# Transposes of the X columns and of the retention queries and keys regrouped into back-to-back pairs inside the GEMM streams, with a second PSUM bank for the retention transposes

A Trainium2 kernel in raw Bass, reviewed for correctness before it was run.

## The reference

~~~python
import jax, jax.numpy as jnp
from jax import lax
import numpy as np
D_MODEL = 2048
BATCH = 1
SEQ = 512
DEPTH = 2
DEC_BATCH = 8
DEC_SEQ = 8
PAST_LEN = 2048
PAGE_SIZE = 128
A_HEADS = 16
A_KV_HEADS = 2
A_GROUP = A_HEADS // A_KV_HEADS
A_HEAD_DIM = 64
A_WIDTH = A_HEADS * A_HEAD_DIM
A_KV_WIDTH = A_KV_HEADS * A_HEAD_DIM
WINDOW = 128
CHUNK = 128
B_GROUPS = 4
B_WIDTH = D_MODEL - A_WIDTH
B_GROUP_DIM = B_WIDTH // B_GROUPS
EVEN_IN = 2 * A_WIDTH + 2 * A_KV_WIDTH + 3 * B_WIDTH
EVEN_OUT = A_WIDTH + B_WIDTH
R_HEADS = 8
R_KEY_DIM = D_MODEL // R_HEADS
R_VAL_DIM = 2 * R_KEY_DIM
R_K_WIDTH = R_HEADS * R_KEY_DIM
R_V_WIDTH = R_HEADS * R_VAL_DIM
R_CHUNK = 128
RET_IN = 2 * R_K_WIDTH + 2 * R_V_WIDTH
MEM_LEN = 256
X_HEADS = 4
X_HEAD_DIM = 128
X_WIDTH = X_HEADS * X_HEAD_DIM
N_ATTN_LAYERS = (DEPTH + 1) // 2
N_RET_LAYERS = DEPTH // 2
EPS = 1e-6
NEG_INF = -1e30
F32 = jnp.float32
kernel_name = 'hybrid_swa_gmlp_retention_step'
def rmsnorm(x, g):
    x32 = x.astype(F32)
    y = x32 * lax.rsqrt(jnp.mean(x32 * x32, axis=-1, keepdims=True) + EPS)
    return (y * g.astype(F32)).astype(x.dtype)
def standardize(x):
    x32 = x.astype(F32)
    xc = x32 - jnp.mean(x32, axis=-1, keepdims=True)
    return xc * lax.rsqrt(jnp.mean(xc * xc, axis=-1, keepdims=True) + EPS)
def alibi_slopes():
    return jnp.exp2(-8.0 * (jnp.arange(A_HEADS, dtype=F32) + 1.0) / A_HEADS)
def retention_log_decay():
    return jnp.log1p(-jnp.exp2(-5.0 - jnp.arange(R_HEADS, dtype=F32)))
def sink_window_attention(q, k, v, q_pos, k_pos, sinks):
    s = jnp.einsum('bnqkgd,bnskd->bnkgqs', q.astype(F32), k.astype(F32)) * (A_HEAD_DIM ** -0.5)
    dist = q_pos[:, :, None] - k_pos[:, None, :]
    valid = (dist >= 0) & (dist < WINDOW) & (k_pos[:, None, :] >= 0)
    slopes = alibi_slopes().reshape(A_KV_HEADS, A_GROUP)[None, None, :, :, None, None]
    s = jnp.where(valid[None, :, None, None], s - slopes * dist.astype(F32)[None, :, None, None], NEG_INF)
    sink = sinks.astype(F32).reshape(A_KV_HEADS, A_GROUP)[None, None, :, :, None, None]
    m = jnp.maximum(jnp.max(s, axis=-1, keepdims=True), sink)
    p = jnp.exp(s - m)
    denom = jnp.sum(p, axis=-1, keepdims=True) + jnp.exp(sink - m)
    return jnp.einsum('bnkgqs,bnskd->bnqkgd', p / denom, v.astype(F32))
def spatial_gate(u, v, w_s, b_s):
    tc = v.shape[2]
    causal = jnp.tril(jnp.ones((tc, tc), dtype=bool))
    ws = jnp.where(causal[None], w_s[:, :tc, :tc].astype(F32), 0.0)
    mixed = jnp.einsum('gij,bnjgc->bnigc', ws, v.astype(F32)) + b_s[:, :tc].astype(F32).T[:, :, None]
    return u.astype(F32) * mixed
def split_even(z):
    sizes = (A_WIDTH, A_KV_WIDTH, A_KV_WIDTH, A_WIDTH, B_WIDTH, B_WIDTH, B_WIDTH)
    idx = [int(i) for i in np.cumsum(sizes)[:-1]]
    return jnp.split(z, idx, axis=-1)
def even_output(x, a, ga, bo, gb, w_out):
    mixed = jnp.concatenate([jax.nn.silu(ga.astype(F32)) * a, jax.nn.silu(gb.astype(F32)) * bo], axis=-1)
    return x + mixed.astype(x.dtype) @ w_out
def shift_band(t):
    prev = jnp.concatenate([jnp.zeros_like(t[:, :1]), t[:, :-1]], axis=1)
    return jnp.concatenate([prev, t], axis=2)
def even_layer_prompt(x, g_mix, w_in, sinks, w_s, b_s, lnv_g, lnv_b, w_out):
    bsz, seq, _ = x.shape
    q, k, v, ga, u, vb, gb = split_even(rmsnorm(x, g_mix) @ w_in)
    nb = seq // WINDOW
    k = k.reshape(bsz, seq, A_KV_HEADS, A_HEAD_DIM)
    v = v.reshape(bsz, seq, A_KV_HEADS, A_HEAD_DIM)
    kb = shift_band(k.reshape(bsz, nb, WINDOW, A_KV_HEADS, A_HEAD_DIM))
    vbk = shift_band(v.reshape(bsz, nb, WINDOW, A_KV_HEADS, A_HEAD_DIM))
    pos = jnp.arange(seq, dtype=jnp.int32).reshape(nb, WINDOW)
    k_pos = jnp.concatenate([pos - WINDOW, pos], axis=1)
    qb = q.reshape(bsz, nb, WINDOW, A_KV_HEADS, A_GROUP, A_HEAD_DIM)
    a = sink_window_attention(qb, kb, vbk, pos, k_pos, sinks).reshape(bsz, seq, A_WIDTH)
    vn = standardize(vb) * lnv_g.astype(F32) + lnv_b.astype(F32)
    gshape = (bsz, seq // CHUNK, CHUNK, B_GROUPS, B_GROUP_DIM)
    bo = spatial_gate(u.reshape(gshape), vn.reshape(gshape), w_s, b_s).reshape(bsz, seq, B_WIDTH)
    return even_output(x, a, ga, bo, gb, w_out), k[:, -WINDOW:], v[:, -WINDOW:]
def even_layer_sample(x, win_k, win_v, g_mix, w_in, sinks, w_s, b_s, lnv_g, lnv_b, w_out):
    bsz, t, _ = x.shape
    q, k, v, ga, u, vb, gb = split_even(rmsnorm(x, g_mix) @ w_in)
    kk = jnp.concatenate([win_k.astype(x.dtype), k.reshape(bsz, t, A_KV_HEADS, A_HEAD_DIM)], axis=1)
    vv = jnp.concatenate([win_v.astype(x.dtype), v.reshape(bsz, t, A_KV_HEADS, A_HEAD_DIM)], axis=1)
    q_pos = (PAST_LEN + jnp.arange(t, dtype=jnp.int32))[None]
    k_pos = (PAST_LEN - WINDOW + jnp.arange(WINDOW + t, dtype=jnp.int32))[None]
    qb = q.reshape(bsz, 1, t, A_KV_HEADS, A_GROUP, A_HEAD_DIM)
    a = sink_window_attention(qb, kk[:, None], vv[:, None], q_pos, k_pos, sinks).reshape(bsz, t, A_WIDTH)
    vn = standardize(vb) * lnv_g.astype(F32) + lnv_b.astype(F32)
    gshape = (bsz, 1, t, B_GROUPS, B_GROUP_DIM)
    bo = spatial_gate(u.reshape(gshape), vn.reshape(gshape), w_s, b_s).reshape(bsz, t, B_WIDTH)
    y = even_output(x, a, ga, bo, gb, w_out)
    return y, kk[:, -WINDOW:], vv[:, -WINDOW:], vn.astype(x.dtype)
def retention_chunk(state, q, k, v, log_g):
    t = q.shape[1]
    i = jnp.arange(t, dtype=F32)
    rel = i[:, None] - i[None, :]
    decay = jnp.where(rel[None] >= 0, jnp.exp(jnp.maximum(rel, 0.0)[None] * log_g[:, None, None]), 0.0)
    scores = jnp.einsum('bthd,bshd->bhts', q, k) * decay[None]
    inner = jnp.einsum('bhts,bshe->bthe', scores, v)
    q_decay = jnp.exp((i[:, None] + 1.0) * log_g[None, :])
    cross = jnp.einsum('bthd,bhde->bthe', q * q_decay[None, :, :, None], state)
    k_decay = jnp.exp((t - 1.0 - i)[:, None] * log_g[None, :])
    new_state = jnp.exp(t * log_g)[None, :, None, None] * state + jnp.einsum('bshd,bshe->bhde', k * k_decay[None, :, :, None], v)
    return new_state, inner + cross
def split_ret(z, bsz, t):
    q, k, v, g = jnp.split(z, [R_K_WIDTH, 2 * R_K_WIDTH, 2 * R_K_WIDTH + R_V_WIDTH], axis=-1)
    q = q.reshape(bsz, t, R_HEADS, R_KEY_DIM).astype(F32)
    k = k.reshape(bsz, t, R_HEADS, R_KEY_DIM).astype(F32) * (R_KEY_DIM ** -0.5)
    v = v.reshape(bsz, t, R_HEADS, R_VAL_DIM).astype(F32)
    return q, k, v, g
def ret_output(x, o, g, w_out):
    bsz, t = x.shape[0], x.shape[1]
    on = standardize(o).reshape(bsz, t, R_V_WIDTH)
    return x + (jax.nn.silu(g.astype(F32)) * on).astype(x.dtype) @ w_out
def odd_layer_prompt(x, g_mix, w_in, w_out):
    bsz, seq, _ = x.shape
    q, k, v, g = split_ret(rmsnorm(x, g_mix) @ w_in, bsz, seq)
    log_g = retention_log_decay()
    nc = seq // R_CHUNK
    def to_chunks(a):
        return a.reshape(bsz, nc, R_CHUNK, a.shape[2], a.shape[3]).swapaxes(0, 1)
    def step(state, qkv):
        qc, kc, vc = qkv
        return retention_chunk(state, qc, kc, vc, log_g)
    state0 = jnp.zeros((bsz, R_HEADS, R_KEY_DIM, R_VAL_DIM), F32)
    state, o = lax.scan(step, state0, (to_chunks(q), to_chunks(k), to_chunks(v)))
    o = o.swapaxes(0, 1).reshape(bsz, seq, R_HEADS, R_VAL_DIM)
    return ret_output(x, o, g, w_out), state.astype(x.dtype)
def odd_layer_sample(x, state, g_mix, w_in, w_out):
    bsz, t, _ = x.shape
    q, k, v, g = split_ret(rmsnorm(x, g_mix) @ w_in, bsz, t)
    new_state, o = retention_chunk(state.astype(F32), q, k, v, retention_log_decay())
    return ret_output(x, o, g, w_out), new_state.astype(state.dtype)
def memory_kv(mem, g_mem, w_k, w_v):
    bsz, m, _ = mem.shape
    h = rmsnorm(mem, g_mem)
    return (h @ w_k).reshape(bsz, m, X_HEADS, X_HEAD_DIM), (h @ w_v).reshape(bsz, m, X_HEADS, X_HEAD_DIM)
def cross_attend(x, g, w_q, w_o, mem_k, mem_v):
    bsz, t, _ = x.shape
    q = (rmsnorm(x, g) @ w_q).reshape(bsz, t, X_HEADS, X_HEAD_DIM)
    s = jnp.einsum('bthd,bmhd->bhtm', q.astype(F32), mem_k.astype(F32)) * (X_HEAD_DIM ** -0.5)
    p = jax.nn.softmax(s, axis=-1)
    o = jnp.einsum('bhtm,bmhd->bthd', p, mem_v.astype(F32)).reshape(bsz, t, X_WIDTH)
    return x + o.astype(x.dtype) @ w_o
def setup_inputs(seed: int = 0) -> dict:
    key = jax.random.key(seed)
    ks = iter(jax.random.split(key, 32))
    def nrm(shape, scale):
        return scale * jax.random.normal(next(ks), shape, F32)
    na, nr = N_ATTN_LAYERS, N_RET_LAYERS
    return {
        'x_prompt': nrm((BATCH, SEQ, D_MODEL), 1.0),
        'x_sample': nrm((DEC_BATCH, DEC_SEQ, D_MODEL), 1.0),
        'cache_win_k': nrm((na, DEC_BATCH, WINDOW, A_KV_HEADS, A_HEAD_DIM), 1.0),
        'cache_win_v': nrm((na, DEC_BATCH, WINDOW, A_KV_HEADS, A_HEAD_DIM), 1.0),
        'state_ret': nrm((nr, DEC_BATCH, R_HEADS, R_KEY_DIM, R_VAL_DIM), 0.3),
        'cache_mem_k': nrm((DEPTH, DEC_BATCH, MEM_LEN, X_HEADS, X_HEAD_DIM), 1.0),
        'cache_mem_v': nrm((DEPTH, DEC_BATCH, MEM_LEN, X_HEADS, X_HEAD_DIM), 1.0),
        'mem_prompt': nrm((BATCH, MEM_LEN, D_MODEL), 1.0),
        'norm_mix': 1.0 + nrm((DEPTH, D_MODEL), 0.02),
        'w_in_even': nrm((na, D_MODEL, EVEN_IN), D_MODEL ** -0.5),
        'attn_sinks': nrm((na, A_HEADS), 1.0),
        'w_spatial': nrm((na, B_GROUPS, CHUNK, CHUNK), CHUNK ** -0.5),
        'b_spatial': 1.0 + nrm((na, B_GROUPS, CHUNK), 0.1),
        'norm_v_g': 1.0 + nrm((na, B_WIDTH), 0.02),
        'norm_v_b': nrm((na, B_WIDTH), 0.02),
        'w_out_even': nrm((na, EVEN_OUT, D_MODEL), EVEN_OUT ** -0.5),
        'w_in_ret': nrm((nr, D_MODEL, RET_IN), D_MODEL ** -0.5),
        'w_out_ret': nrm((nr, R_V_WIDTH, D_MODEL), R_V_WIDTH ** -0.5),
        'norm_cross': 1.0 + nrm((DEPTH, D_MODEL), 0.02),
        'norm_mem': 1.0 + nrm((DEPTH, D_MODEL), 0.02),
        'w_xq': nrm((DEPTH, D_MODEL, X_WIDTH), D_MODEL ** -0.5),
        'w_xk': nrm((DEPTH, D_MODEL, X_WIDTH), D_MODEL ** -0.5),
        'w_xv': nrm((DEPTH, D_MODEL, X_WIDTH), D_MODEL ** -0.5),
        'w_xo': nrm((DEPTH, X_WIDTH, D_MODEL), X_WIDTH ** -0.5),
        'norm_final': 1.0 + nrm((D_MODEL,), 0.02),
    }
def reference(x_prompt, x_sample, cache_win_k, cache_win_v, state_ret, cache_mem_k, cache_mem_v, mem_prompt,
              norm_mix, w_in_even, attn_sinks, w_spatial, b_spatial, norm_v_g, norm_v_b, w_out_even,
              w_in_ret, w_out_ret, norm_cross, norm_mem, w_xq, w_xk, w_xv, w_xo, norm_final):
    xp, xs = x_prompt, x_sample
    wkp, wvp, rsp, mkp, mvp = [], [], [], [], []
    wks, wvs, rss, cvs = [], [], [], []
    for layer in range(DEPTH):
        i = layer // 2
        if layer % 2 == 0:
            params = (norm_mix[layer], w_in_even[i], attn_sinks[i], w_spatial[i], b_spatial[i],
                      norm_v_g[i], norm_v_b[i], w_out_even[i])
            xp, kp, vp = even_layer_prompt(xp, *params)
            xs, ksn, vsn, cv = even_layer_sample(xs, cache_win_k[i], cache_win_v[i], *params)
            wkp.append(kp)
            wvp.append(vp)
            wks.append(ksn)
            wvs.append(vsn)
            cvs.append(cv)
        else:
            xp, sp = odd_layer_prompt(xp, norm_mix[layer], w_in_ret[i], w_out_ret[i])
            xs, ss = odd_layer_sample(xs, state_ret[i], norm_mix[layer], w_in_ret[i], w_out_ret[i])
            rsp.append(sp)
            rss.append(ss)
        mk, mv = memory_kv(mem_prompt, norm_mem[layer], w_xk[layer], w_xv[layer])
        mkp.append(mk)
        mvp.append(mv)
        xp = cross_attend(xp, norm_cross[layer], w_xq[layer], w_xo[layer], mk, mv)
        xs = cross_attend(xs, norm_cross[layer], w_xq[layer], w_xo[layer], cache_mem_k[layer], cache_mem_v[layer])
    y_prompt = rmsnorm(xp, norm_final)
    y_sample = rmsnorm(xs, norm_final)
    return (y_prompt, y_sample,
            jnp.stack(wkp), jnp.stack(wvp), jnp.stack(rsp), jnp.stack(mkp), jnp.stack(mvp),
            jnp.stack(wks), jnp.stack(wvs), jnp.stack(rss), jnp.stack(cvs))
_drawn_inputs = setup_inputs
def setup_inputs(seed=0):
    import zlib
    import numpy as np
    out = dict(_drawn_inputs(seed))
    spreads = {}
    factors = {'norm_v_g': 2.741,
     'norm_v_b': 2.874,
     'norm_cross': 8.0,
     'norm_mem': 2.803,
     'norm_final': 2.838}
    for name, (base, spread) in spreads.items():
        noise = np.random.default_rng([zlib.crc32(name.encode()), seed]).standard_normal(out[name].shape)
        drawn = base * np.exp(spread * noise) if base else spread * noise
        out[name] = __import__('jax').numpy.asarray(drawn.astype(out[name].dtype))
    for name, factor in factors.items():
        out[name] = (out[name] * factor).astype(out[name].dtype)
    return out
~~~

## The kernel before

This version passed the check below.

Parts that the change does not touch are left out, as marked.

~~~python
from contextlib import ExitStack
import numpy as np
import concourse.bass as bass
from concourse import mybir
F32 = mybir.dt.float32
F32R = mybir.dt.float32r
ALU = mybir.AluOpType
ACT = mybir.ActivationFunctionType
AXX = mybir.AxisListType.X
P = 128
D = 2048
KT = D // P
SEQ = 512
DEC_B, DEC_T = 8, 8
NS = DEC_B * DEC_T
NT = SEQ // P
AH, AD, AG = 16, 64, 8
AW = AH * AD
WIN = 128
BW = D - AW
BG = 4
EVEN_IN = 2 * AW + 2 * 128 + 3 * BW
RH, RK, RV = 8, 256, 512
XH, XD, MEM = 4, 128, 256
XW = XH * XD
EPS = 1e-6
CW = 512
GK = 2
GPC = KT // GK
RING = 4
PT = NT + 1
HB = NS // 2
MASKED = -1e33
CONSTS = dict(ident=128, dist=256, slope=16, sbias=128, strip=120, tril=128, smask=64, qd=16, qd2=16, kd=8, kq=8, kmask=4, klow=1, gp=16)
COFF = {}
_o = 0
for _n, _w in CONSTS.items():
    COFF[_n] = (_o, _w)
    _o += _w
NCONST = _o
def shape_constants():
# ... lines 42 to 50 left out
    put("slope", np.tile(slopes, (P, 1)))
# ... lines 52 to 64 left out
    qd[:, :8] = g[None] ** (i[:, None] + 1)
    qd[:, 8:] = g[None] ** (row_t[:, None] + 1)
    put("qd", qd)
    put("qd2", qd ** 2)
    put("kd", g[None] ** (P - 1 - i[:, None]) * RK ** -0.5)
    put("kq", g[None] ** (DEC_T - 1 - row_t[:, None]) * RK ** -0.5)
    put("kmask", (i[:, None] % HB) // DEC_T == np.arange(DEC_B // 2)[None])
    put("klow", -((i // HB) % 2.0))
    put("gp", np.tile(np.concatenate([g ** P, g ** DEC_T]), (P, 1)))
    rdec = np.zeros((RH, P, P + NS), np.float32)
    rdec[:, :, :P] = np.where(i[None, :, None] <= i[None, None], g[:, None, None] ** (-i[None, :, None] - 1.0), 0) * RK ** -0.5
    rdec[:, :NS, P:] = np.where((same & (s[:, None] % DEC_T <= s[None] % DEC_T))[None],
                                g[:, None, None] ** (-(s % DEC_T)[None, :, None] - 1.0), 0) * RK ** -0.5
    zmask = np.zeros((P, DEC_B, NS), np.float32)
    for b in range(DEC_B):
        zmask[:, b, b * DEC_T:(b + 1) * DEC_T] = 1.0
    return c, rdec, zmask.reshape(P, DEC_B * NS)
class Bag:
    pass
class Lin:
    def __init__(self, c, k=0, i=0):
        self.c, self.k, self.i = c, k, i
    def at(self, d=0):
        return self.c + d + (self.k * self.i if self.k else 0)
    def quarter(self, d=0):
        return (self.c + d) // RING + ((self.k // RING) * self.i if self.k else 0)
class BankPlan:
    def __init__(self):
        self.uses, self.fulls, self.where = [0] * 8, [0] * 8, {}
    def add(self, stage, names, trips=1):
        u, f = [0] * 8, [0] * 8
        mine = []
        for name, bank, signals in names:
            mine.append((name, bank, self.uses[bank] + u[bank], self.fulls[bank] + f[bank]))
            u[bank] += 1
            f[bank] += signals
        for name, bank, n, m in mine:
            self.where[stage, name] = (bank, n, u[bank], m, f[bank])
        for b in range(8):
            self.uses[b] += trips * u[b]
            self.fulls[b] += trips * f[b]
XT_BANKS = [5, 6, 7]
GORD = [4, 5, 0, 1, 2, 3, 6, 7]
GAINS = ["norm_mem0", "norm_mem1", "norm_mix0", "norm_mix1", "norm_cross0", "norm_cross1"]
GM = 2 * KT
GX = 4 * KT
EARLY = {8: 0, 13: 1, 18: 2, 23: 3, 28: 4}
FOURTH = {5: 0, 9: 1, 13: 2, 17: 3, 21: 4}
BRIEF = {4: 0, 5: 1, 6: 2, 7: 3, 8: 4}
THIRD = {13: 0, 18: 1, 23: 2, 28: 3, 31: 4}
CROSS = ["S0", "qs", "S1", "pT0", "SS0", "K3", "PV0", "K4", "S2", "oT0", "SS1", "pT1", "K5", "PV1", "K6", "S3", "oT1", "pT2", "SS2", "K7",
         "PV2", "oT2", "SS3", "pT3", "PV3", "PR", "oT3"]
KEYS = {23: "kT0", 24: "kT1", 28: "K0", 31: "K1", 35: "K2"}
ZT_STEPS = {1: 11, 3: "s1", 5: 0, 6: "s0", 7: 1, 10: 2, 12: 3, 15: 4, 17: 5, 20: 6, 22: 7, 25: 12, 27: 13, 28: 14, 31: 15}
def acc_uses(tag, tiles):
    return [((tag, t), t, t != tiles[-1]) for t in tiles]
ALL = list(range(NT + 1))
E_POINTS = [(4, "qT"), (6, "Kb"), (10, "Ss"), (17, "pTs"), (25, "PVs")] + \
    [(7 + 8 * b, f"Q{kv}{b}") for b in range(NT) for kv in "KL"] + [(11 + 8 * b, f"pT{b}") for b in range(NT)] + \
    [(13 + 8 * b, f"PV{b}") for b in range(NT)]
E_POINTS.sort()
LN_AFTER = ["QK1", "QK3"]
E_BANK = dict(qT=5, Kb=7, Ss=7, pTs=7, PVs=7, QK=5, QL=6, pT=6, PV=7)
RB_POINTS = [(2 + 4 * c, f"T{c}") for c in range(NT)] + [(5 + 4 * c, f"ST{c}") for c in range(NT)] + [(18, "T4"), (22, "ST4")]
RC_POINTS = [(2, "OI")] + [(4 + 9 * c, f"O{c}") for c in range(NT)] + \
    [(5 + 9 * c, f"U{c}0") for c in range(NT)] + [(7 + 9 * c, f"U{c}1") for c in range(NT)] + \
    [(p, f"W{b}0") for b, p in enumerate((3, 8, 12, 17, 21, 26, 30, 35))] + \
    [(p + 1, f"W{b}1") for b, p in enumerate((3, 8, 12, 17, 21, 26, 30, 35))]
RC_DRAINS = [(p + 2 if n[0] == "O" else p, n) for p, n in RC_POINTS]
ORD = [b for g in range(DEC_B // 2) for b in (g, g + DEC_B // 2)]
RA_POINTS = [(12 + 4 * n, name) for n, name in enumerate(("M00", "M01", "M02", "M10", "M11", "M12"))]
for _l in (RB_POINTS, RC_POINTS, RC_DRAINS, RA_POINTS):
    _l.sort()
def r_bank(name):
    return {"T": 5, "S": 6, "O": 6, "U": 7, "W": 7, "M": 5 + (name[-1] == "1")}[name[0]]
def make_plan():
    plan = BankPlan()
    plan.groups = {}
    plan.st = {}
    state = Bag()
    state.g, state.xt, state.st, state.hi, state.split = 0, 0, 0, 0, 0
    def weights(stage, chunks):
        plan.groups[stage] = state.g
        state.g += GPC * chunks
    def xt(stage, names):
        for n in names:
            plan.add(stage, [(("xt", n), XT_BANKS[state.xt % len(XT_BANKS)], True)])
            state.xt += 1
    plan.hi, plan.split = {}, {}
    def highs(stage, names):
        for n in names:
            plan.hi[stage, n] = state.hi
            state.hi += 1
    def splits(stage, names):
        for n in names:
            plan.split[stage, n] = state.split
            state.split += 1
    def columns(c):
        return [4 * c + j for j in range(4)] + [("s", c)]
    def sqrt(stage, n):
        plan.st[stage] = state.st
        state.st += n
    sqrt("mem", 1)
    weights("mem", 4)
    plan.add("mem", [("gains", 5, True), ("xgains", 4, True)])
    state.xt = 1
    xt("mem", range(16))
    highs("mem", range(16))
    for l in range(2):
        for c in (2 * l, 2 * l + 1):
            plan.add("mem", acc_uses(c, [2 * l, 2 * l + 1]))
    sqrt("n0", 1)
    late = []
    for g in range(1, GPC):
        late += [(1, g - 1)] + ([("s", g // 2)] if g % 2 else [])
    xt("n0", [(0, g) for g in range(GPC)] + late + [(1, GPC - 1)])
    late = []
    for g in range(1, GPC):
        late += [(1, g - 1)] + ([] if g % 2 else [("s", g // 2 - 1)])
    highs("n0", [(0, g) for g in range(GPC)] + late + [(1, GPC - 1), ("s", 3)])
    splits("n0", [("s", c) for c in range(4)])
# ... lines 186 to 200 left out
    plan.add("eout", acc_uses("acc", ALL), trips=4)
    def staged(st):
        xt(st, columns(0) + columns(1) + columns(2) + columns(3))
        highs(st, [8, ("sp", 0), 9, ("sp", 1), ("s", 0), 10, ("sp", 2), 11, ("sp", 3), ("s", 1), ("s", 2)] + columns(3))
        splits(st, [("sp", 0), ("sp", 1), ("s", 0), ("sp", 2), ("sp", 3), ("s", 1), ("s", 2), ("s", 3)])
    staged("x0")
    for layer in range(2):
        s = f"x{layer}"
# ... lines 209 to 229 left out
        if layer == 0:
# ... lines 231 to 236 left out
            plan.add("retA", acc_uses("acc", ALL))
            body = [(n, r_bank(n), True) for _, n in RB_POINTS] + acc_uses("B", ALL) + \
                [("OI", 5, True)] + [(n, r_bank(n), True) for _, n in RC_POINTS if n != "OI"] + acc_uses("C", ALL) + \
                [(n, r_bank(n), True) for _, n in RA_POINTS]
# ... lines 241 to 244 left out
            plan.add("rout", acc_uses("acc", ALL), trips=8)
            staged("x1")
    sqrt("fin", 1)
    plan.total = state.g
    return plan
PLAN = make_plan()
def build(nc, I, O, consts, rdec_d, zmask_d, x_scratch, mix_scratch):
    plan = PLAN
    with ExitStack() as ctx:
        def sb(name, shape, dt=F32):
            return ctx.enter_context(nc.sbuf_tensor(name, shape, dt))
        def sem(name):
            return ctx.enter_context(nc.semaphore(name))
# ... lines 258 to 271 left out
        bank = [ctx.enter_context(nc.psum_tensor(f"bank{b}", [P, 512], F32)) for b in range(8)]
# ... lines 273 to 289 left out
        X = R2[:, 0:5 * D].rearrange("p (t n) -> p t n", n=D)
        Z = R1[:, 0:5 * D].rearrange("p (t n) -> p t n", n=D)
# ... lines 292 to 302 left out
        KV, SG = c.take(5, 256), c.take(5, AW)
        qst, qT, kT = c.take(NT, P), c.take(SEQ), c.take(SEQ + NS)
        S = c.take(2, 260)
# ... lines 306 to 402 left out
        def _(sp):
# ... lines 404 to 411 left out
            for l in range(2):
                for n, w in enumerate((I.w_xk, I.w_xv)):
                    chunk(Lin(plan.groups["mem"] + GPC * (2 * l + n)), w[l], 0)
            base = plan.groups["even"]
            w = I.w_in_even[0]
            chunk(Lin(base), w, AW, 256)
            with sp.Fori(0, 2) as i:
                chunk(Lin(base + GPC, GPC, i), w, CW * i)
            for pair, col in enumerate((2304 + BW, 1280, 2304, 2304 + 2 * BW)):
                with sp.Fori(0, 2) as i:
                    chunk(Lin(base + GPC * (3 + 2 * pair), GPC, i), w, col + CW * i)
# ... lines 423 to 432 left out
            def chunk_a(L, h):
                for g in range(GPC):
                    sp.wait_ge(lo_ready, L.at(g - RING + 1))
                    for n, loaded in enumerate((raw_loaded, keys_loaded)):
                        src = wr.rearrange("(k p) n -> p k n", p=P)[:, GK * g:GK * g + GK, bass.ds(n * RH * RK + RK * h, RK)]
                        sp.dma_start(raw[:, g % RING, :, n * RK:(n + 1) * RK], src).then_inc(loaded[g % RING], 16)
# ... lines 439 to 469 left out
        def _(pe):
            def gemm(L, stage, tag, i=0, tiles=ALL, width=CW, groups=GPC, g0=0, between=None, parts=(xh, xl), order=range(GPC), k0=0):
                th, tl = parts
                for g in range(groups):
                    slot = (g0 + g) % RING
                    pe.wait_ge(lo_ready, L.at(g0 + g + 1))
                    hi, lo = whi[:, slot], wlo[:, slot]
                    for n, t in enumerate(tiles):
                        if between:
                            between(PT * g + n)
# ... lines 480 to 506 left out
                        head = slice(n * P, (n + 1) * P)
                        for kk in range(GK):
                            k = GK * g + kk
                            first, last = g == 0 and kk == 0, g == GPC - 1 and kk == GK - 1
                            if n < NT:
                                pe.matmul(bank[n][:, :], hi[:, kk, head], xh[:, k, :], start=first, stop=False)
                                pe.matmul(bank[n][:, :], hi[:, kk, head], xl[:, k, :], start=False, stop=False)
                                mm = pe.matmul(bank[n][:, :], lo[:, kk, head], xh[:, k, :], start=False, stop=last)
                            else:
                                pe.matmul(bank[n][:, :], xs[:, k, :], hi[:, kk, :], start=first, stop=False)
                                mm = pe.matmul(bank[n][:, :], xs[:, k, :], lo[:, kk, :], start=False, stop=last)
                        if n == NT:
                            mm.then_inc(w_used, 1)
                        elif g == GPC - 1:
                            mm.then_inc(full[n], 1)
            def wait_apart():
                pe.nop().then_inc(waited, 1)
            def tp(out, in_, n=P):
                return pe.transpose(out, in_, cst[0:n, 0:n])
            def xt_half(stage, name, src, g):
                pe.wait_ge(*is_free(stage, ("xt", name)))
                bk = bank_of(stage, ("xt", name))
                for kk in range(GK):
                    for m in range(2):
                        mm = tp(bk[:, kk * 256 + m * P:kk * 256 + (m + 1) * P], src[:, m, (GK * g + kk) * P:(GK * g + kk + 1) * P])
                mm.then_inc(FULL(stage, ("xt", name)), 1)
            def xt_k(stage, k, src):
                pe.wait_ge(*is_free(stage, ("xt", k)))
                bk = bank_of(stage, ("xt", k))
                for t in range(NT):
                    mm = tp(bk[:, t * P:(t + 1) * P], src[:, t, k * P:(k + 1) * P])
                mm.then_inc(FULL(stage, ("xt", k)), 1)
            def xt_s(stage, name, src, k0, n):
                pe.wait_ge(*is_free(stage, ("xt", name)))
                bk = bank_of(stage, ("xt", name))
                for j in range(n):
                    mm = tp(bk[:, j * NS:(j + 1) * NS], src[0:NS, NT, (k0 + j) * P:(k0 + j + 1) * P], NS)
                mm.then_inc(FULL(stage, ("xt", name)), 1)
            def xt_ready(stage, *names):
                for name in names:
                    pe.wait_ge(*is_drained(stage, ("xt", name)))
            def split_ready(stage, name):
                pe.wait_ge(split_done, plan.split[stage, name] + 1)
            def column_step(stage, source, i, c, points, step):
                if step not in points:
                    return
                j = points[step]
                tag, i = source[1](i)
                if j == 0:
                    for t in range(NT):
                        pe.wait_ge(*is_drained(source[0], (tag, t), i))
                if j < 4:
                    xt_k(stage, 4 * c + j, X)
                else:
                    pe.wait_ge(*is_drained(source[0], (tag, NT), i))
                    xt_s(stage, ("s", c), X, 4 * c, 4)
            def first_use(stage, step):
                g, n = divmod(step, PT)
                if n == 0 and g < 4 and (stage, ("sp", g)) in plan.split:
                    split_ready(stage, ("sp", g))
                elif n == 0:
                    xt_ready(stage, GK * g, GK * g + 1)
                elif n == NT and g % 2 == 0:
                    split_ready(stage, ("s", g // 2))
            pe.wait_ge(consts_in, 16)
            pe.wait_ge(gains_in, 16)
            pe.wait_ge(*is_free("mem", "gains"))
            tp(bank_of("mem", "gains")[:, 0:GM], grow, GM).then_inc(FULL("mem", "gains"), 1)
            pe.wait_ge(mem_in, 32)
            for n in range(3):
                xt_half("mem", n, memX, n)
            def mem_step(ch, step):
                g, n = divmod(step, PT)
                if n == 0:
                    if ch % 2 == 0:
                        xt_ready("mem", GPC * (ch // 2) + g)
                    if ch == 3 and g:
                        xt_half("n0", (1, g - 1), X[:, 2:4], g - 1)
                elif ch == 0 and g + 3 < GPC:
                    xt_half("mem", g + 3, memX, g + 3)
                elif ch == 0 and g == GPC - 1:
                    pe.wait_ge(xgains_in, 32)
                    pe.wait_ge(*is_free("mem", "xgains"))
                    tp(bank_of("mem", "xgains")[:, 0:GX], xgrow, GX).then_inc(FULL("mem", "xgains"), 1)
                elif ch == 1:
                    xt_half("mem", GPC + g, memX, g)
                elif ch == 2:
                    if g == 0:
                        pe.wait_ge(x_in, 80)
                    xt_half("n0", (0, g), X[:, 0:2], g)
                elif ch == 3 and g % 2:
                    xt_s("n0", ("s", g // 2), X, 4 * (g // 2), 4)
            for ch in range(4):
                l = ch // 2
                gemm(Lin(plan.groups["mem"] + GPC * ch), "mem", ch, tiles=[2 * l, 2 * l + 1], between=lambda step: mem_step(ch, step))
            xt_half("n0", (1, GPC - 1), X[:, 2:4], GPC - 1)
            def n0_step(step):
                g, n = divmod(step, PT)
                if n == 0:
                    xt_ready("n0", (0, g), (1, g))
                elif n == NT and g % 2 == 0:
                    split_ready("n0", ("s", g // 2))
# ... lines 609 to 634 left out
            def window_step(stage, j, i, name):
# ... lines 636 to 653 left out
                elif kind == "QK":
                    ks = 0 if b else P
                    pe.wait_ge(*is_free(stage, f"QL{b}", i))
                    wait_apart()
                    for kv, half in enumerate((name, f"QL{b}")):
                        h = slice(64 * kv, 64 * kv + 64)
                        mm = pe.matmul(bank_of(stage, half)[:, ks:256], qT[h, b * P:(b + 1) * P],
# ... lines 661 to 688 left out
            def window_steps(stage, j, i, step):
                for point, name in E_POINTS:
                    if point == step:
                        window_step(stage, j, i, name)
            for pair in range(4):
# ... lines 694 to 709 left out
            for k in (8, 9):
                xt_k("zt", k, Z)
            for n in range(2):
                pe.wait_ge(*is_free("epost", f"o{n}"))
# ... lines 714 to 718 left out
                mm.then_inc(FULL("epost", f"o{n}"), 1)
            xt_k("zt", 10, Z)
            def zt_step(step):
                g, n = divmod(step, PT)
# ... lines 723 to 735 left out
                if name in ("s0", "s1"):
                    xt_s("zt", name, Z, 8 * int(name[1]), 8)
                else:
                    xt_k("zt", name, Z)
            def eout_acc(i):
                return "acc", i
            from_eout, from_rout = ("eout", eout_acc), ("rout", eout_acc)
            def eout_step(i, step):
                if i == 0:
                    zt_step(step)
                else:
                    column_step("x0", from_eout, i - 1, i - 1, THIRD if i == 3 else EARLY, step)
            for i in range(4):
                gemm(Lin(plan.groups["eout"] + GPC * i), "eout", "acc", i, between=lambda step: eout_step(i, step), order=GORD)
            def query_step(l, step):
                st, source = (("x0", from_eout), ("x1", from_rout))[l]
                column_step(st, source, 3 + 4 * l, 3, FOURTH, step)
                first_use(st, step)
            def cross(l):
# ... lines 755 to 891 left out
                def out_step(n, step):
# ... lines 893 to 898 left out
                    if n and l == 0:
                        column_step("n1", from_x0, n - 1, n - 1, BRIEF, step)
                for n in range(4):
                    gemm(Lin(plan.groups[st + "o"]), st + "o", n, groups=2, g0=2 * n, k0=12,
# ... lines 903 to 906 left out
            def ret_first(step):
                column_step("n1", from_x0, 3, 3, FOURTH, step)
                first_use("n1", step)
            gemm(Lin(base), "retA", "acc", between=ret_first)
            def retention_step(stage, h, i, name):
# ... lines 912 to 948 left out
                elif name == "OI":
                    pe.wait_ge(*is_drained(stage, ("B", NT), i))
                    pe.wait_ge(*is_drained(stage, "ST4", i))
                    pe.wait_ge(qz_ready, h + 1)
                    wait_apart()
# ... lines 954 to 979 left out
                mm.then_inc(FULL(stage, name), 1)
            def retention_steps(points, stage, h, i, step):
                for point, name in points:
                    if point == step:
                        retention_step(stage, h, i, name)
            with pe.Fori(0, RH - 1) as h:
                gemm(Lin(base + GPC, 3 * GPC, h), "ret", "B", h, between=lambda step: retention_steps(RB_POINTS, "ret", h, h, step))
                gemm(Lin(base + 2 * GPC, 3 * GPC, h), "ret", "C", h, between=lambda step: retention_steps(RC_POINTS, "ret", h, h, step))
                gemm(Lin(base + 3 * GPC, 3 * GPC, h), "ret", "A", h, between=lambda step: retention_steps(RA_POINTS, "ret", h, h, step))
            h = RH - 1
            L = base + GPC + 3 * GPC * h
            gemm(Lin(L), "retZ", "B", between=lambda step: retention_steps(RB_POINTS, "retZ", h, 0, step))
            gemm(Lin(L + GPC), "retZ", "C", between=lambda step: retention_steps(RC_POINTS, "retZ", h, 0, step))
            def mixed_steps(half, step):
# ... lines 994 to 997 left out
            L = plan.groups["rout"]
# ... lines 999 to 1001 left out
            def rout_step(i, step):
                if i == 4:
                    mixed_steps(1, step)
                else:
                    column_step("x1", from_rout, i - 1, i - 5, THIRD if i == 7 else EARLY, step)
            for i in range(4, 8):
                gemm(Lin(L + GPC * i), "rout", "acc", i, between=lambda step: rout_step(i, step), parts=(xl, xh),
                     order=GORD if i == 7 else range(GPC))
            cross(1)
        @block.scalar
        def _(act):
            def hi(L, g):
                if L.k == 0 and L.c + g >= plan.total:
                    return
                s = (L.c + g) % RING
                act.wait_ge(raw_loaded[s], 16 * (L.quarter(g) + 1))
                head, inside = divmod(L.c + g - plan.groups["ret"], 3 * GPC)
                if 0 <= head < RH and inside < GPC:
                    act.wait_ge(keys_loaded[s], Lin(32 * head + 16 * (inside // RING + 1), 32 if L.k else 0, L.i).at())
                if not (L.k == 0 and L.c + g < RING):
                    act.wait_ge(w_used, L.at(g - RING + 1))
                act.activation(whi[:, s], raw[:, s], ACT.Copy).then_inc(hi_ready, 1)
            def chunk(L, groups=GPC, g0=0, between=None, evac=None):
                for g in range(groups):
                    if between:
                        between(range(PT * g, PT * (g + 1)))
                    if evac and g == groups - 1:
                        evac()
                    hi(L, g0 + g + RING)
            def copy(dst, src, **kw):
                return act.activation(dst, src, ACT.Copy, **kw)
            def hi_half(stage, name, g, tok, gains):
                act.wait_ge(*is_full(stage, ("xt", name)))
                bk = bank_of(stage, ("xt", name))
                for kk in range(GK):
                    k = GK * g + kk
                    ins = copy(xh[:, k, tok:tok + 256], bk[:, kk * 256:(kk + 1) * 256], scale=gain(gains, k))
                ins.then_inc(xt_hi_ready, 1)
            def hi_k(stage, k, gains):
                act.wait_ge(*is_full(stage, ("xt", k)))
                bk = bank_of(stage, ("xt", k))
                kw = dict(scale=gain(gains, k)) if gains else {}
                copy(xh[:, k, :], bk[:, :], **kw).then_inc(xt_hi_ready, 1)
            def stage_k(stage, k, gains):
                act.wait_ge(*is_full(stage, ("xt", k)))
                copy(stg[:, k], bank_of(stage, ("xt", k))[:, :], scale=gain(gains, k)).then_inc(FREE(stage, ("xt", k)), 1)
            def split_hi(g):
                copy(xh[:, GK * g:GK * g + GK, :], stg[:, GK * g:GK * g + GK]).then_inc(xt_hi_ready, 1)
            def hi_s(stage, c):
                act.wait_ge(*is_drained(stage, ("xt", ("s", c))))
                copy(xs[:, 4 * c:4 * c + 4, 0:NS], stgs[:, c]).then_inc(xt_hi_ready, 1)
            def column_his(stage, c, points, gains, steps, staged=False):
                for point, j in points.items():
                    if point in steps and j < 4:
                        (stage_k if staged else hi_k)(stage, 4 * c + j, gains)
            def third_columns(stage, gains, steps):
                g = steps[0] // PT
                if 3 <= g < 7:
                    split_hi(g - 3)
                if g == 4:
                    hi_s(stage, 0)
                column_his(stage, 2, THIRD, gains, steps)
                if g == 6:
                    hi_s(stage, 1)
                if g == 7:
                    hi_s(stage, 2)
            def fourth_columns(stage, gains, steps):
                g = steps[0] // PT
                column_his(stage, 3, FOURTH, gains, steps)
                if g == 5:
                    hi_s(stage, 3)
                    sqrt(plan.st[stage], 5)
            def zt_hi(name):
                if isinstance(name, int):
                    hi_k("zt", name, None)
                    return
                act.wait_ge(*is_full("zt", ("xt", name)))
                q = int(name[1])
                copy(xs[:, 8 * q:8 * q + 8, 0:NS], bank_of("zt", ("xt", name))[:, :].rearrange("p (k n) -> p k n", n=NS)).then_inc(xt_hi_ready, 1)
            def rstd(n):
                act.wait_ge(rstd_ready, n)
            def squares(src, tiles, junk):
                for t in tiles:
                    r = rows(t)
                    act.drain()
                    act.activation(junk[0:r, :], src[0:r, t], ACT.Square, accum_out=sq[0:r, t, 0:1]).then_inc(squares_done, 1)
            def chunk_squares(stage, tag, i, n):
                for t in ALL:
                    r = rows(t)
                    act.wait_ge(*is_drained(stage, (tag, t), i))
                    act.activation(junk[0:r, :], X[0:r, t, bass.ds(CW * n, CW)], ACT.Square, accum_out=sq[0:r, t, bass.ds(n, 1)])\
                        .then_inc(squares_done, 1)
                    act.drain()
            def sqrt(n, cols):
                act.wait_ge(var_ready, n + 1)
                act.activation(stat[:, 16:16 + cols], stat[:, 8:8 + cols], ACT.Sqrt).then_inc(std_ready, 1)
            def load_gain(g):
                act.dma_start(gbc, g.partition_broadcast(P)).then_inc(g_in, 16)
            def load_x(scratch):
                for t in range(NT):
                    src = x_scratch[t * P:(t + 1) * P, :] if scratch else I.x_prompt[0, t * P:(t + 1) * P, :]
# ... lines 1103 to 1107 left out
            for m in range(2):
                act.dma_start(memX[:, m], I.mem_prompt[0, m * P:(m + 1) * P, :]).then_inc(mem_in, 16)
            for n, g in enumerate((I.norm_mix, I.norm_cross)):
                act.dma_start(xgrow[GM * n:GM * (n + 1), :], g.rearrange("l (k p) -> (l k) p", p=P)).then_inc(xgains_in, 16)
            hi(Lin(0), 0)
# ... lines 1113 to 1263 left out
            def window_steps(stage, j, i, steps):
                for point, name in E_POINTS:
                    if point in steps:
                        window_step(stage, j, i, name)
                        if stage == "pair1" and name in LN_AFTER:
# ... lines 1269 to 1304 left out
            for pair in range(4):
                stage = f"pair{pair}"
                for i in (range(2) if pair == 3 else [None]):
                  with ExitStack() as loop:
# ... lines 1309 to 1313 left out
                    L = Lin(base + GPC * (3 + 2 * pair + i)) if pair == 3 else Lin(base + GPC * (3 + 2 * pair), GPC, i)
# ... lines 1315 to 1338 left out
            def eout_steps(i, steps):
                g = steps[0] // PT
                if i == 0:
                    for point, name in ZT_STEPS.items():
                        if point in steps:
                            zt_hi(name)
                    if g == 1:
                        act.wait_ge(outs_done, 16 * 6)
                        load_x(False)
                elif i < 3:
                    column_his("x0", i - 1, EARLY, "norm_cross0", steps, True)
                else:
                    third_columns("x0", "norm_cross0", steps)
# ... lines 1352 to 1354 left out
            def cross(l):
# ... lines 1356 to 1374 left out
                def query_steps(steps):
                    g = steps[0] // PT
                    fourth_columns(st, f"norm_cross{l}", steps)
                    if g == 5:
                        act.dma_start(Vm, O.mem_v_prompt[l, 0].rearrange("(m p) h d -> p m (h d)", p=P)).then_inc(vm_in, 16)
                    for point, name in KEYS.items():
                        if point in steps and name[0] == "K":
                            keys_evac(int(name[1]))
                        elif point in steps:
                            m = int(name[2])
                            act.wait_ge(*is_full(st, name))
# ... lines 1386 to 1442 left out
                def out_steps(n, steps):
                    if l == 0 and n:
                        column_his("n1", n - 1, BRIEF, "norm_mix1", steps)
                        if steps[0]:
                            hi_s("n1", n - 1)
# ... lines 1448 to 1538 left out
            chunk(Lin(base), between=ret_steps, evac=lambda: qk_evac("retA", 0))
            def retention_steps(step, points, stage, h, i, steps):
                for point, name in points:
                    if point in steps:
                        step(stage, h, i, name)
            for b in range(4):
                load_state(0, b)
            with act.Fori(0, RH - 1) as h:
                head_start("ret", h, h)
                chunk(Lin(base + GPC, 3 * GPC, h), between=lambda steps: retention_steps(values_step, RB_POINTS, "ret", h, h, steps), evac=lambda: v_evac("ret", h))
                chunk(Lin(base + 2 * GPC, 3 * GPC, h), between=lambda steps: retention_steps(gates_step, RC_DRAINS, "ret", h, h, steps), evac=lambda: c_evac("ret", h, h))
                chunk(Lin(base + 3 * GPC, 3 * GPC, h), between=lambda steps: retention_steps(mixed_step, RA_POINTS, "ret", h, h, steps), evac=lambda: qk_evac("ret", h))
# ... lines 1551 to 1555 left out
            head_start("retZ", h, 0)
            chunk(Lin(base + GPC + 3 * GPC * h), between=lambda steps: retention_steps(values_step, RB_POINTS, "retZ", h, 0, steps), evac=lambda: v_evac("retZ", 0))
            L = Lin(base + 2 * GPC + 3 * GPC * h)
            for g in range(GPC):
# ... lines 1560 to 1587 left out
            def rout_steps(i, steps):
                if i < 3:
                    column_his("x1", i - 1, EARLY, "norm_cross1", steps, True)
                else:
                    third_columns("x1", "norm_cross1", steps)
# ... lines 1593 to 1601 left out
        def _(v):
# ... lines 1603 to 1727 left out
            def window_step(stage, j, i, name):
                kind = name.rstrip("0123")
                b = int(name[-1]) if kind in ("QK", "RD", "PV") else 0
                if kind == "QK":
                    ks = 0 if b else P
                    for kv, half in enumerate((name, f"QL{b}")):
                        v.wait_ge(*is_full(stage, half, i))
                        v.scalar_tensor_tensor(S[:, kv, ks:256], dist[:, ks:256], slope[:, bass.ds(AG * kv + j, 1)],
# ... lines 1736 to 1800 left out
            for pair in range(4):
# ... lines 1802 to 1811 left out
                for i in (range(2) if pair == 3 else [None]):
                  with ExitStack() as loop:
# ... lines 1814 to 1823 left out
                    L = Lin(base + GPC * (3 + 2 * pair + i)) if pair == 3 else Lin(base + GPC * (3 + 2 * pair), GPC, i)
# ... lines 1825 to 1874 left out
            v.wait_ge(x_in, 160)
            def out_columns(stage, source, p0, L, gains):
                for i in range(4):
                    residual(source, "acc", p0 + i, Lin(L + GPC * i), slice(CW * i, CW * (i + 1)), GPC)
                    if i < 2:
                        stage_s(stage, i, gains)
# ... lines 1881 to 2018 left out
            def values_step(stage, h, i, name):
                if name[0] == "S":
# ... lines 2021 to 2027 left out
                    do(v.tensor_tensor(STm[0:r, c, 0:r], bk[0:r, 0:r], dec, ALU.mult).then_inc(FREE(stage, name), 1))
                elif name == "T4":
                    v.wait_ge(*is_drained(stage, name, i))
                    for k in range(2):
# ... lines 2032 to 2089 left out
            def head(stage, h, i, L):
                for _, n in RB_POINTS:
                    values_step(stage, h, i, n)
                decayed_keys(h, 0)
# ... lines 2094 to 2140 left out
_INS = ["x_prompt", "x_sample", "cache_win_k", "cache_win_v", "state_ret", "cache_mem_k", "cache_mem_v", "mem_prompt",
        "norm_mix", "w_in_even", "attn_sinks", "w_spatial", "b_spatial", "norm_v_g", "norm_v_b", "w_out_even",
        "w_in_ret", "w_out_ret", "norm_cross", "norm_mem", "w_xq", "w_xk", "w_xv", "w_xo", "norm_final"]
_OUTS = [("y_prompt", (1, SEQ, D)), ("y_sample", (DEC_B, DEC_T, D)),
# ... lines 2145 to 2149 left out
def kernel(**inputs):
# ... lines 2151 to 2156 left out
    I.x_prompt, I.x_sample, I.cache_win_k, I.cache_win_v, I.state_ret, I.cache_mem_k, I.cache_mem_v, I.mem_prompt, \
        I.norm_mix, I.w_in_even, I.attn_sinks, I.w_spatial, I.b_spatial, I.norm_v_g, I.norm_v_b, I.w_out_even, \
        I.w_in_ret, I.w_out_ret, I.norm_cross, I.norm_mem, I.w_xq, I.w_xk, I.w_xv, I.w_xo, I.norm_final = [
            nc.dram_tensor(f"in_{n}", given[n].shape, F32, kind="ExternalInput").ap() for n in _INS]
# ... lines 2161 to 2164 left out
    for name, a in (("consts", c), ("ret_decay", rdec), ("batch_mask", zmask)):
        arrays[name] = a
        aps.append(nc.dram_tensor(name, a.shape, F32, kind="ExternalInput").ap())
    O.y_prompt, O.y_sample, O.win_k_prompt, O.win_v_prompt, O.ret_state_prompt, O.mem_k_prompt, O.mem_v_prompt, \
        O.win_k_sample, O.win_v_sample, O.ret_state_sample, O.chunk_v = [
            nc.dram_tensor(f"out_{n}", shape, F32, kind="ExternalOutput").ap() for n, shape in _OUTS]
    x_scratch = nc.dram_tensor("x_scratch", (SEQ + NS, D), F32).ap()
    mix_scratch = nc.dram_tensor("mix_scratch", (2 * KT, P, SEQ + NS), F32).ap()
# ... lines 2173 to 2176 left out
~~~

## The change

The interleaved PE transposes are issued in pairs instead of one at a time, so the weight GEMMs are interrupted less often. The schedules `EARLY`, `THIRD`, `FOURTH` and `BRIEF` now map a GEMM step to a tuple of columns, and the PE and ScalarE walkers loop over that tuple. In the retention head, `T0`/`T1` and `T2`/`T3` are issued together. `T1` and `T3` move to bank 7, so a pair does not wait for one bank to drain.

~~~diff
--- before.py
+++ after.py
@@ -107,12 +107,12 @@
 GORD = [4, 5, 0, 1, 2, 3, 6, 7]
 GAINS = ["norm_mem0", "norm_mem1", "norm_mix0", "norm_mix1", "norm_cross0", "norm_cross1"]
 GM = 2 * KT
 GX = 4 * KT
-EARLY = {8: 0, 13: 1, 18: 2, 23: 3, 28: 4}
-FOURTH = {5: 0, 9: 1, 13: 2, 17: 3, 21: 4}
-BRIEF = {4: 0, 5: 1, 6: 2, 7: 3, 8: 4}
-THIRD = {13: 0, 18: 1, 23: 2, 28: 3, 31: 4}
+EARLY = {8: (0, 1), 18: (2, 3), 28: (4,)}
+FOURTH = {6: (0, 1), 13: (2, 3), 20: (4,)}
+BRIEF = {4: (0, 1), 7: (2, 3, 4)}
+THIRD = {13: (0, 1), 23: (2, 3), 31: (4,)}
 CROSS = ["S0", "qs", "S1", "pT0", "SS0", "K3", "PV0", "K4", "S2", "oT0", "SS1", "pT1", "K5", "PV1", "K6", "S3", "oT1", "pT2", "SS2", "K7",
          "PV2", "oT2", "SS3", "pT3", "PV3", "PR", "oT3"]
 KEYS = {23: "kT0", 24: "kT1", 28: "K0", 31: "K1", 35: "K2"}
 ZT_STEPS = {1: 11, 3: "s1", 5: 0, 6: "s0", 7: 1, 10: 2, 12: 3, 15: 4, 17: 5, 20: 6, 22: 7, 25: 12, 27: 13, 28: 14, 31: 15}
@@ -124,9 +124,9 @@
     [(13 + 8 * b, f"PV{b}") for b in range(NT)]
 E_POINTS.sort()
 LN_AFTER = ["QK1", "QK3"]
 E_BANK = dict(qT=5, Kb=7, Ss=7, pTs=7, PVs=7, QK=5, QL=6, pT=6, PV=7)
-RB_POINTS = [(2 + 4 * c, f"T{c}") for c in range(NT)] + [(5 + 4 * c, f"ST{c}") for c in range(NT)] + [(18, "T4"), (22, "ST4")]
+RB_POINTS = [(p, f"T{c}") for c, p in enumerate((2, 2, 9, 9))] + [(p, f"ST{c}") for c, p in enumerate((5, 7, 12, 14))] + [(18, "T4"), (22, "ST4")]
 RC_POINTS = [(2, "OI")] + [(4 + 9 * c, f"O{c}") for c in range(NT)] + \
     [(5 + 9 * c, f"U{c}0") for c in range(NT)] + [(7 + 9 * c, f"U{c}1") for c in range(NT)] + \
     [(p, f"W{b}0") for b, p in enumerate((3, 8, 12, 17, 21, 26, 30, 35))] + \
     [(p + 1, f"W{b}1") for b, p in enumerate((3, 8, 12, 17, 21, 26, 30, 35))]
@@ -135,8 +135,10 @@
 RA_POINTS = [(12 + 4 * n, name) for n, name in enumerate(("M00", "M01", "M02", "M10", "M11", "M12"))]
 for _l in (RB_POINTS, RC_POINTS, RC_DRAINS, RA_POINTS):
     _l.sort()
 def r_bank(name):
+    if name in ("T1", "T3"):
+        return 7
     return {"T": 5, "S": 6, "O": 6, "U": 7, "W": 7, "M": 5 + (name[-1] == "1")}[name[0]]
 def make_plan():
     plan = BankPlan()
     plan.groups = {}
@@ -549,18 +551,18 @@
                 pe.wait_ge(split_done, plan.split[stage, name] + 1)
             def column_step(stage, source, i, c, points, step):
                 if step not in points:
                     return
-                j = points[step]
                 tag, i = source[1](i)
-                if j == 0:
-                    for t in range(NT):
-                        pe.wait_ge(*is_drained(source[0], (tag, t), i))
-                if j < 4:
-                    xt_k(stage, 4 * c + j, X)
-                else:
-                    pe.wait_ge(*is_drained(source[0], (tag, NT), i))
-                    xt_s(stage, ("s", c), X, 4 * c, 4)
+                for j in points[step]:
+                    if j == 0:
+                        for t in range(NT):
+                            pe.wait_ge(*is_drained(source[0], (tag, t), i))
+                    if j < 4:
+                        xt_k(stage, 4 * c + j, X)
+                    else:
+                        pe.wait_ge(*is_drained(source[0], (tag, NT), i))
+                        xt_s(stage, ("s", c), X, 4 * c, 4)
             def first_use(stage, step):
                 g, n = divmod(step, PT)
                 if n == 0 and g < 4 and (stage, ("sp", g)) in plan.split:
                     split_ready(stage, ("sp", g))
@@ -1050,11 +1052,12 @@
             def hi_s(stage, c):
                 act.wait_ge(*is_drained(stage, ("xt", ("s", c))))
                 copy(xs[:, 4 * c:4 * c + 4, 0:NS], stgs[:, c]).then_inc(xt_hi_ready, 1)
             def column_his(stage, c, points, gains, steps, staged=False):
-                for point, j in points.items():
-                    if point in steps and j < 4:
-                        (stage_k if staged else hi_k)(stage, 4 * c + j, gains)
+                for point, several in points.items():
+                    for j in several:
+                        if point in steps and j < 4:
+                            (stage_k if staged else hi_k)(stage, 4 * c + j, gains)
             def third_columns(stage, gains, steps):
                 g = steps[0] // PT
                 if 3 <= g < 7:
                     split_hi(g - 3)
~~~

## The check

The check is the build for the chip, then a run in the instruction-level simulator with its race detector on. The run must end, and the outputs must be finite and agree with the reference within bounds. The ways it can end:

A. it passes
B. a data race: two accesses to the same memory (SBUF, PSUM or DRAM) that nothing orders, a PSUM bank conflict among them
C. a semaphore race: a wait that different increments can meet, or an increment or clear that is not ordered with a wait and can change what the wait sees
D. deadlock or hang: instructions wait on each other for ever, whether the build finds the cycle, the simulator stops, or the run times out
E. NaN or inf turns up in an output or on the way
F. wrong values: finite, but they differ from the reference by more than the check allows
G. a read of memory that was never written or still holds another tile's data, or an access out of bounds
H. the build refuses the kernel: no space, an operand or instruction that the hardware rules do not allow, or a check of the builder such as low-precision accumulation
I. the chip stops the program with an error

## The review, before the run

**1. Order of `xt_hi_ready` increments in the staged stages (least trusted).** ScalarE increments this one counter for every finished high part. `highs(...)` records each one's position in `plan.hi`, and the readers can all use their positions only if ScalarE runs in exactly that order. For `x0` and `x1` the list is unchanged: `[8, ("sp", 0), 9, ("sp", 1), ("s", 0), 10, ("sp", 2), 11, ("sp", 3), ("s", 1), ("s", 2)]`.

With the old `THIRD = {13: 0, 18: 1, 23: 2, 28: 3, 31: 4}` and `PT = 5`, `third_columns` ran as follows:
- g=2: 8
- g=3: sp0, 9
- g=4: sp1, s0, 10
- g=5: sp2, 11
- g=6: sp3, s1
- g=7: s2

That is the list exactly.

With the new `{13: (0, 1), 23: (2, 3), 31: (4,)}` it runs:
- g=2: 8, 9
- g=3: sp0
- g=4: sp1, s0, 10, 11
- g=5: sp2
- g=6: sp3, s1
- g=7: s2

Counted from the stage's base, sp0 is planned as the 2nd increment and is now the 3rd. Column 9 is now the 2nd. Likewise sp2 is planned 7th and is now 8th, with column 11 as 7th.

The low part of sp0 must subtract `xh[:, 0:2]`, which `split_hi(0)` writes. Its wait, taken from `plan.hi`, is base+2, and column 9 already meets that at g=2. ScalarE still has `hi(L, 2 + RING)` to run before `split_hi(0)`. The read of `xh` and the ScalarE write are then unordered; sp2 has the same gap against `split_hi(2)`.

Columns 9 and 11 only wait longer than needed, so no cycle follows. The stale `xh` holds finite GEMM operands, so the symptom is a race or wrong numbers rather than NaN. The consumer code is not shown. For sp0 the fault would be masked if, for example, that engine handled column 9 first, or waited for a later weight `hi_ready` before the split.

**2. Other column schedules.**
- `EARLY` uses `stage_k`, which increments the bank's FREE and not `xt_hi_ready`. Column order is kept.
- `FOURTH` still yields 12, 13, 14, 15, then `hi_s(stage, 3)` at g=5. Safe.
- `BRIEF` yields columns 0, 1 in g=0 and 2, 3, then `hi_s`, in g=1. The order is the old one.

**3. Banks of the column transposes.** `XT_BANKS` rotates over three banks and the PE issue order is unchanged. In `BRIEF`, step 7 puts columns 2, 3 and s on the third, first and second bank of the rotation. It needs columns 0 and 1 drained, and their high parts run in ScalarE's g=0, before any wait on group 1. No cycle.

**4. WAR on `xh` in the third chunk.** `GORD` starts with k-groups 4 and 5. Columns 8 and 9 (group 4) are written after step 13, and 10 and 11 (group 5) after step 23. Both groups have been consumed by then.

**5. Retention transposes.** Sorted, the PE order is T0, T1, ST0, ST1, T2, T3, ST2, ST3, T4, ST4. The plan takes its bank counts from the same sorted list and `r_bank`, so trip counts follow.
- Bank 7: T1 follows the previous head's U/W drains, T3 follows T1, and U/W follow T3.
- T0 and T2 stay on bank 5, ST on bank 6.
- ScalarE meets T0, T1 in g=0 and T2, T3 in g=1, each after the PE can issue them. No deadlock.
- T1 can now drain before ST0. A single transposed-key buffer would therefore race. A buffer per chunk or a double buffer is safe, because T2 still follows ST0 and ST1. This is an open but smaller doubt.

**6. Python and the rest.** In `column_step`, `tag, i = source[1](i)` is evaluated once, before the loop. One-element tuples carry their commas. Shapes, dtypes and arithmetic are untouched.

The changed increment order without a changed `highs` list is a concrete missing ordering, and a race detector should report it before values are compared.

Chances: A 0.15, B 0.70, C 0.02, D 0.04, E 0.01, F 0.06, G 0.01, H 0.01, I 0.00.

Forecast: B.

## The result

The version failed with a data race.

~~~text
RaceCondition: Single-core race (core 0)
WRITE(xT_lo) without proper synchronization with prior op READ(xT_lo) which is PE instruction #4308, but this WRITE is only synchronized with PE instructions through #4305.
Prior Instruction I-5160 :  PE Matmult out=[dt.float32@bank3_set:[[512, 128], [1, 512]]] in=[dt.float32r@w_hi_set+2048:[[4096, 128], [1, 512]], dt.float32r@xT_lo_set+384:[[8192, 128], [1, 128]]] start_tensor_calc=False stop_tensor_calc=False tile_size=(128, 128) tile_position=(0, 0) 
Current Instruction I-15175 : DVE TensorTensor wait:S[xt_hi_ready]>=56 out=[dt.float32r@xT_lo_set:[[8192, 128], [1, 1024]]] in=[dt.float32@R1_set:[[10240, 128], [1, 1024]], dt.float32@xT_hi_set:[[8192, 128], [1, 1024]]] op=AluOpType.subtract  update:S[split_done]++1
~~~

## The repair

A later version passed the same check. Against the failing version:

~~~diff
--- before.py
+++ after.py
@@ -105,19 +105,19 @@
             self.fulls[b] += trips * f[b]
 XT_BANKS = [5, 6, 7]
 GORD = [4, 5, 0, 1, 2, 3, 6, 7]
 GAINS = ["norm_mem0", "norm_mem1", "norm_mix0", "norm_mix1", "norm_cross0", "norm_cross1"]
 GM = 2 * KT
 GX = 4 * KT
 EARLY = {8: (0, 1), 18: (2, 3), 28: (4,)}
 FOURTH = {6: (0, 1), 13: (2, 3), 20: (4,)}
 BRIEF = {4: (0, 1), 7: (2, 3, 4)}
-THIRD = {13: (0, 1), 23: (2, 3), 31: (4,)}
+THIRD = {13: (0,), 18: (1,), 23: (2,), 28: (3,), 31: (4,)}
 CROSS = ["S0", "qs", "S1", "pT0", "SS0", "K3", "PV0", "K4", "S2", "oT0", "SS1", "pT1", "K5", "PV1", "K6", "S3", "oT1", "pT2", "SS2", "K7",
          "PV2", "oT2", "SS3", "pT3", "PV3", "PR", "oT3"]
 KEYS = {23: "kT0", 24: "kT1", 28: "K0", 31: "K1", 35: "K2"}
 ZT_STEPS = {1: 11, 3: "s1", 5: 0, 6: "s0", 7: 1, 10: 2, 12: 3, 15: 4, 17: 5, 20: 6, 22: 7, 25: 12, 27: 13, 28: 14, 31: 15}
 def acc_uses(tag, tiles):
     return [((tag, t), t, t != tiles[-1]) for t in tiles]
 ALL = list(range(NT + 1))
 E_POINTS = [(4, "qT"), (6, "Kb"), (10, "Ss"), (17, "pTs"), (25, "PVs")] + \
     [(7 + 8 * b, f"Q{kv}{b}") for b in range(NT) for kv in "KL"] + [(11 + 8 * b, f"pT{b}") for b in range(NT)] + \
~~~

## Why

The cause is `THIRD = {13: (0, 1), 23: (2, 3), 31: (4,)}` set against an unchanged list in `staged`: `[8, ("sp", 0), 9, ("sp", 1), ("s", 0), 10, ("sp", 2), 11, ("sp", 3), ("s", 1), ("s", 2)]`. `xt_hi_ready` is one counter. A reader waits for a position in that list, so the positions all name their items only while ScalarE increments in the same order.

**The value 56.**
- The `mem` stage has 16 high parts.
- The `n0` stage has 8 + 10 + 2 = 20.
- The output stage transposes 18 things: columns 8, 9 and 10, then the 15 entries of `ZT_STEPS`. If each is registered once, `x0` starts after 16 + 20 + 18 = 54. That `highs` call is among the lines left out, but the total agrees with the message.
- Column 8 is then increment 55 and `("sp", 0)` is planned as 56. The reported instruction fits this: DVE waits for `S[xt_hi_ready]>=56`, subtracts 1024 columns (two k-blocks of 512) of `xT_hi` and writes the start of `xT_lo`.

**Before the change.** In the last output chunk ScalarE ran column 8 at g=2, then `hi(L, g0 + g + RING)`, then `split_hi(0)` at g=3. That `hi` waits `w_used` for `L.at(g - RING + 1)` with g = 2 + 4. So PE must have finished stream positions 0 to 2. With `GORD = [4, 5, 0, 1, 2, 3, 6, 7]`, position 2 is k-group 0, the last use of the old contents of `xh[:, 0:2]` and `xl[:, 0:2]` in this phase. Increment 56 came from `split_hi(0)`, so it also told DVE that those reads were over.

**After the change.** Both columns are transposed at step 13 and ScalarE writes the high parts of both at g=2. Column 9 makes the counter 56, and `split_hi(0)` makes it 57. DVE's wait now reaches back only to column 9's transposes. The `between` hook runs ahead of a tile's matmuls, and step 13 is 5·2 + 3, which is tile 3 of position 2.

The prior read matches that place: output `bank3`, `xT_lo_set+384` (3·128, k-block 0), and `w_hi_set+2048` (slot 2 at 1024 per slot). It is PE #4308, while the wait covers only through #4305. DVE may therefore overwrite the low parts that PE still multiplies with.

**The repair.** Only the `THIRD` line changes: `{13: (0,), 18: (1,), 23: (2,), 28: (3,), 31: (4,)}`. ScalarE again runs 8; sp0, 9; sp1, s0, 10; sp2, 11; sp3, s1; s2, which is the list. Increment 56 is again `split_hi(0)`, behind the `w_used` wait. This cures the ordering and does not merely quiet the check.

The paired `EARLY`, `FOURTH` and `BRIEF`, the loops over tuples, the new `RB_POINTS` and bank 7 for `T1` and `T3` all remain in the passing version, so they are not the fault.

**Not settled.** By count, `("sp", 2)` is off in the same way, with column 11 taking its position. `x1` shares the list and `THIRD`. The same wait also no longer orders DVE's read of `xh` after the write by `split_hi(0)`. The message holds one report, so none of these is shown separately. Keeping the pairs and reordering the `highs` list instead is not run.

## On a chip

It could do harm on a chip. The Trainium skill's page "Trainium Architecture — The Big Picture" says engines run in parallel, order themselves only through semaphores, and that unsynchronised access to one memory is a real hazard. By the code, the output GEMM could use overwritten low parts, or the subtraction could use an `xh` block not yet rewritten, giving finite wrong numbers with nothing to stop the run; no run shown measured this.

## The review in hindsight

The forecast was right, and the deciding step was listing ScalarE's increments group by group for the old and new `THIRD` and comparing both with the `highs` list. It found that column 9 now meets the wait meant for sp0.

One real gap is a victim it did not name. It expected DVE's read of `xh` to race with ScalarE's write, which by the code is also left unordered by that wait. The tool reported DVE's write of `xl` against a PE matmul read.

The review quoted `hi(L, 2 + RING)` as work still ahead of `split_hi(0)`, but did not follow its `w_used` wait. That wait was what put PE's position 2 before the split. Point 4 checked overwriting only for `xh` and columns 8 to 11. It did not check the split's write of `xl[:, 0:2]`, which k-group 0 is still reading at step 13, just where the pair was placed.

## What to carry to other kernels

When several kinds of event increment one semaphore and a table turns event names into counts, any change to the schedule must be replayed against that table in the producer's real order, for every stage that shares it. Replay the total order, not just each kind's own order: here columns 8 to 11 stayed in order among themselves, and only their order against the splits changed. Also list what each wait guarantees through the producer's earlier waits, because moving an increment ahead of one of those can drop an ordering that no line at the consumer shows.
